# Rescheduling the per-head attention pipeline across the engines, with a fused lambda scaling of the second softmax map

A Trainium2 kernel in raw Bass, reviewed for correctness before it was run.

## The reference

~~~python
import math
import jax, jax.numpy as jnp
from jax import lax
import numpy as np
D_MODEL = 1024
BATCH = 1
SEQ = 512
DEPTH = 2
N_A = DEPTH // 2
N_B = DEPTH - N_A
CONV_WIDTH = 3
N_HEADS = 8
HEAD_DIM = 64
V_DIM = 2 * HEAD_DIM
D_FF = 4 * D_MODEL
Q_BLOCK = 128
EPS = 1e-6
NEG_INF = -1e30
kernel_name = "yoco_shortconv_diffattn_trunk"
def rms_norm(x, g):
    xf = x.astype(jnp.float32)
    y = xf * lax.rsqrt(jnp.mean(xf * xf, axis=-1, keepdims=True) + EPS)
    return (y * g.astype(jnp.float32)).astype(x.dtype)
def lambda_init_fn(layer_idx):
    return 0.8 - 0.6 * math.exp(-0.3 * layer_idx)
def short_conv_mixer(h, w_in, conv_w, w_out):
    bcv = h @ w_in
    b_gate, c_gate, v = jnp.split(bcv, 3, axis=-1)
    u = c_gate * v
    u = lax.conv_general_dilated(
        u, conv_w[:, None, :].astype(u.dtype),
        window_strides=(1,), padding=[(CONV_WIDTH - 1, 0)],
        dimension_numbers=("NWC", "WIO", "NWC"),
        feature_group_count=D_MODEL)
    return (b_gate * u) @ w_out
def squared_relu_mlp(h, w_up, w_down):
    a = jax.nn.relu(h @ w_up)
    return (a * a) @ w_down
def shared_kv(x, kv_norm, w_kv, k_norm):
    b, s, _ = x.shape
    kv = rms_norm(x, kv_norm) @ w_kv
    k = kv[..., :N_HEADS * 2 * HEAD_DIM].reshape(b, s, N_HEADS, 2, HEAD_DIM)
    k = rms_norm(k, k_norm)
    v = kv[..., N_HEADS * 2 * HEAD_DIM:].reshape(b, s, N_HEADS, V_DIM)
    return k, v
def diff_attention(h, k, v, w_q, q_norm, lq1, lk1, lq2, lk2, sub_norm, w_o, lam_init):
    b, s, _ = h.shape
    q = (h @ w_q).reshape(b, s, N_HEADS, 2, HEAD_DIM)
    q = rms_norm(q, q_norm)
    lam = (jnp.exp(jnp.sum(lq1.astype(jnp.float32) * lk1.astype(jnp.float32)))
           - jnp.exp(jnp.sum(lq2.astype(jnp.float32) * lk2.astype(jnp.float32)))
           + lam_init)
    scale = HEAD_DIM ** -0.5
    outs = []
    for i in range(s // Q_BLOCK):
        q_end = (i + 1) * Q_BLOCK
        qb = q[:, i * Q_BLOCK:q_end]
        kb = k[:, :q_end]
        vb = v[:, :q_end]
        sc = jnp.einsum('bqhcd,bkhcd->bhcqk', qb, kb,
                        preferred_element_type=jnp.float32) * scale
        q_pos = i * Q_BLOCK + jnp.arange(Q_BLOCK)
        k_pos = jnp.arange(q_end)
        causal = k_pos[None, :] <= q_pos[:, None]
        p = jax.nn.softmax(jnp.where(causal, sc, NEG_INF), axis=-1)
        a = p[:, :, 0] - lam * p[:, :, 1]
        outs.append(jnp.einsum('bhqk,bkhe->bqhe', a.astype(vb.dtype), vb))
    o = jnp.concatenate(outs, axis=1)
    o = rms_norm(o, sub_norm) * (1.0 - lam_init)
    return o.reshape(b, s, N_HEADS * V_DIM) @ w_o
def setup_inputs(seed: int = 0) -> dict:
    key = jax.random.key(seed)
    ks = jax.random.split(key, 24)
    f32 = jnp.float32
    def nrm(k, shape, scale):
        return jax.random.normal(k, shape, f32) * scale
    def gain(k, shape):
        return 1.0 + 0.02 * jax.random.normal(k, shape, f32)
    D = D_MODEL
    return {
        "x": jax.random.normal(ks[0], (BATCH, SEQ, D), f32),
        "a_norm": gain(ks[1], (N_A, D)),
        "a_w_in": nrm(ks[2], (N_A, D, 3 * D), D ** -0.5),
        "a_conv": nrm(ks[3], (N_A, CONV_WIDTH, D), CONV_WIDTH ** -0.5),
        "a_w_out": nrm(ks[4], (N_A, D, D), D ** -0.5),
        "kv_norm": gain(ks[5], (D,)),
        "w_kv": nrm(ks[6], (D, N_HEADS * 2 * HEAD_DIM + N_HEADS * V_DIM), D ** -0.5),
        "k_norm": gain(ks[7], (HEAD_DIM,)),
        "b_norm": gain(ks[8], (N_B, D)),
        "w_q": nrm(ks[9], (N_B, D, N_HEADS * 2 * HEAD_DIM), D ** -0.5),
        "q_norm": gain(ks[10], (N_B, HEAD_DIM)),
        "lam_q1": nrm(ks[11], (N_B, HEAD_DIM), 0.1),
        "lam_k1": nrm(ks[12], (N_B, HEAD_DIM), 0.1),
        "lam_q2": nrm(ks[13], (N_B, HEAD_DIM), 0.1),
        "lam_k2": nrm(ks[14], (N_B, HEAD_DIM), 0.1),
        "sub_norm": gain(ks[15], (N_B, V_DIM)),
        "w_o": nrm(ks[16], (N_B, N_HEADS * V_DIM, D), (N_HEADS * V_DIM) ** -0.5),
        "mlp_norm": gain(ks[17], (DEPTH, D)),
        "w_up": nrm(ks[18], (DEPTH, D, D_FF), D ** -0.5),
        "w_down": nrm(ks[19], (DEPTH, D_FF, D), D_FF ** -0.5),
    }
def reference(x, a_norm, a_w_in, a_conv, a_w_out, kv_norm, w_kv, k_norm,
              b_norm, w_q, q_norm, lam_q1, lam_k1, lam_q2, lam_k2, sub_norm,
              w_o, mlp_norm, w_up, w_down):
    k_sh = None
    v_sh = None
    for l in range(DEPTH):
        if l < N_A:
            x = x + short_conv_mixer(rms_norm(x, a_norm[l]), a_w_in[l],
                                     a_conv[l], a_w_out[l])
        else:
            j = l - N_A
            x = x + diff_attention(rms_norm(x, b_norm[j]), k_sh, v_sh, w_q[j],
                                   q_norm[j], lam_q1[j], lam_k1[j], lam_q2[j],
                                   lam_k2[j], sub_norm[j], w_o[j],
                                   lambda_init_fn(l))
        x = x + squared_relu_mlp(rms_norm(x, mlp_norm[l]), w_up[l], w_down[l])
        if l == N_A - 1:
            k_sh, v_sh = shared_kv(x, kv_norm, w_kv, k_norm)
    return x
_drawn_inputs = setup_inputs
def setup_inputs(seed=0):
    import zlib
    import numpy as np
    out = dict(_drawn_inputs(seed))
    spreads = {}
    factors = {'kv_norm': 6.849,
     'k_norm': 8.0,
     'b_norm': 8.0,
     'q_norm': 8.0,
     'lam_k1': 3.357,
     'lam_q2': 3.85,
     'lam_k2': 5.641,
     'sub_norm': 8.0,
     'mlp_norm': 2.83}
    for name, (base, spread) in spreads.items():
        noise = np.random.default_rng([zlib.crc32(name.encode()), seed]).standard_normal(out[name].shape)
        drawn = base * np.exp(spread * noise) if base else spread * noise
        out[name] = __import__('jax').numpy.asarray(drawn.astype(out[name].dtype))
    for name, factor in factors.items():
        out[name] = (out[name] * factor).astype(out[name].dtype)
    return out
~~~

## The kernel before

This version passed the check below.

Parts that the change does not touch are left out, as marked.

~~~python
import math
from contextlib import ExitStack
import concourse.bass as bass
from concourse import mybir
F32 = mybir.dt.float32
F32R = mybir.dt.float32r
BF16 = mybir.dt.bfloat16
ALU = mybir.AluOpType
ACT = mybir.ActivationFunctionType
AX_X = mybir.AxisListType.X
P = 128
T = 512
TB = T // P
D = 1024
KC = D // P
F = 4 * D
NQ = 4
H = 8
HD = 64
EPS = 1e-6
NEG = -1e30
LAM_INIT = 0.8 - 0.6 * math.exp(-0.3 * 1)
SLAB = 1024
RAW = 2
RING = 4
AHEAD = 2
ACC = 4
BC, STAT = 6, 7
B_Q, B_AT, B_O, B_BC = 4, 5, 6, 7
HEAD_AHEAD = 2
N_IN, N_OUT = 24, 8
S_IN = 0
S_OUT = S_IN + N_IN
S_MLP0 = S_OUT + N_OUT
S_V = S_MLP0 + NQ * 16
S_K = S_V + 8
S_Q = S_K + 8
S_WO = S_Q + H
S_MLP1 = S_WO + 8
S_END = S_MLP1 + NQ * 16
# ... lines 41 to 45 left out
def freed(n):
    if n >= S_WO and n < S_WO + 2:
        return n - 1
    if S_Q + 2 <= n < S_WO:
        return n - 1
    return n - RING + 1 if n >= RING else 0
def at_start(i):
    return isinstance(i, int) and i == 0
def heads(engine, head):
    head(0, 0, None, 1, 2)
# ... lines 56 to 61 left out
def build(nc, x, a_norm, a_w_in, a_conv, a_w_out, kv_norm, w_kv, k_norm, b_norm, w_q, q_norm,
          lam_q1, lam_k1, lam_q2, lam_k2, sub_norm, w_o, mlp_norm, w_up, w_down, out):
    with ExitStack() as ctx:
        def sb(name, shape, dt=F32):
            return ctx.enter_context(nc.sbuf_tensor(name, shape, dt))
        def sem(name):
            return ctx.enter_context(nc.semaphore(name))
# ... lines 69 to 84 left out
        mhalf = sb("mhalf", [P, 8])
        gains = sb("gains", [P, 5, KC])
        conv = sb("conv", [P, 3, KC])
        hg = sb("hg", [P, 3])
        hgs = sb("hgs", [P, 3])
        lamv = sb("lamv", [P, 4, HD])
        lamp = sb("lamp", [P, HD])
        lams = sb("lams", [P, 8])
        nms = sb("nms", [P, 4, TB])
        rcol = sb("rcol", [P, 4, TB])
        r2 = sb("r2", [P, TB])
        qms = sb("qms", [P, 2, 8])
        qpw = sb("qpw", [P, 8])
        oms = sb("oms", [P, 8])
        ors = sb("ors", [P, 8])
        nmax = sb("nmax", [P, 2, 2])
        rsum = sb("rsum", [P, 2, 2])
        rinv = sb("rinv", [P, 2, 2])
        lrin = sb("lrin", [P, 2])
        ps = ctx.enter_context(nc.psum_tensor("ps", [P, 8, T], F32))
        g_a, g_m0, g_m1, g_kv, g_b = range(5)
        mix = [work[:, i * T:(i + 1) * T] for i in range(7)]
        U0 = 2 * T
        sqb = [work[:, 6 * T - 1024 + i * T:6 * T - 1024 + (i + 1) * T] for i in range(2)]
        p_buf = [work[:, (4 + 2 * i) * T:(6 + 2 * i) * T].rearrange("p (c k) -> p c k", c=2) for i in range(2)]
        at_hi = [ah[:, 0, :].rearrange("p (j q) -> p j q", j=2), ah[:, 2:4, :].rearrange("p a (j q) -> p (a j) q", j=2)]
        at_lo = [ah[:, 1, :].rearrange("p (j q) -> p j q", j=2), ah[:, 4:6, :].rearrange("p a (j q) -> p (a j) q", j=2)]
        q_hi, q_lo = [ah[:, 6 + 2 * b, :] for b in range(2)], [ah[:, 7 + 2 * b, :] for b in range(2)]
        k_hi, k_lo = [ah[:, 10 + 2 * b, :] for b in range(2)], [ah[:, 11 + 2 * b, :] for b in range(2)]
        v_hi, v_lo = ah[:, 14, :].rearrange("p (t e) -> p t e", t=TB), ah[:, 15, :].rearrange("p (t e) -> p t e", t=TB)
        v_all = kv[:, 8:16, :].rearrange("p a b -> p (a b)").rearrange("p (t f) -> p t f", t=TB)
        x_tok = kv[:, 0:8, :].rearrange("p a b -> p (a b)").rearrange("p (t f) -> p t f", t=TB)
        raw_qk = [work[:, 0:T], work[:, 2 * T:3 * T]]
        sq_qk = [work[:, T:2 * T], work[:, 3 * T:4 * T]]
        o_sb, o_sq = work[:, 2 * T:3 * T], work[:, 3 * T:4 * T]
        h_of = [h1, h2, h1, h2, h1, h2, h1]
        s_x = [sem(f"s_x{t}") for t in range(TB)]
# ... lines 122 to 151 left out
        s_qbc = sem("s_qbc")
        s_qn = sem("s_qn")
        s_qhi = sem("s_qhi")
        s_qlo = sem("s_qlo")
# ... lines 156 to 159 left out
        s_exp = sem("s_exp")
        s_sc = sem("s_sc")
        s_at = sem("s_at")
        s_T = sem("s_T")
# ... lines 164 to 170 left out
        s_obc = sem("s_obc")
        s_on = sem("s_on")
        s_fT = sem("s_fT")
        s_fc = sem("s_fc")
# ... lines 175 to 224 left out
        def _(pool):
# ... lines 226 to 248 left out
            def head_scale(i, b, sq):
# ... lines 250 to 252 left out
                nc.gpsimd.tensor_tensor(sq.rearrange("p (t c d) -> p t c d", t=TB, c=2),
                                        qpw[:].rearrange("p (t c) -> p t c", c=2).unsqueeze(3).to_broadcast([P, TB, 2, HD]),
                                        rcol[:, NORM_B, :].unsqueeze(2).unsqueeze(3).to_broadcast([P, TB, 2, HD]),
                                        ALU.mult).then_inc(s_qrs, 1)
            def out_scale(h):
                pool.wait_ge(s_oms, h + 1)
# ... lines 259 to 262 left out
                nc.gpsimd.memset(t[b][:, j, 0:P].bitcast(F32), 0.0).then_inc(s_zero, 1)
            for i in range(H + 2):
                head_scale(i, i % 2, sq_qk[i % 2])
            def qk_lo(h, b, raw):
                pool.wait_ge(s_qhi, h * 2 + 1)
                nc.gpsimd.tensor_tensor(q_lo[b], raw, q_hi[b].bitcast(F32), ALU.subtract).then_inc(s_qlo, 1)
                pool.wait_ge(s_qhi, h * 2 + 2)
                nc.gpsimd.tensor_tensor(k_lo[b], kv[:, bass.ds(h, 1), :].rearrange("p a b -> p (a b)"), k_hi[b].bitcast(F32),
                                        ALU.subtract).then_inc(s_qlo, 1)
            def v_split(h):
                pool.wait_ge(s_vhi, h + 1)
                nc.gpsimd.tensor_tensor(v_lo, v_all[:, :, bass.ds(h * P, P)], v_hi.bitcast(F32), ALU.subtract).then_inc(s_vlo, 1)
            def out_lo(h):
                pool.wait_ge(s_hi, h + (8 * I_O + 1))
                nc.gpsimd.tensor_tensor(h2[:, 1, bass.ds(h, 1), :].rearrange("p a b -> p (a b)"), o_sb,
                                        h2[:, 0, bass.ds(h, 1), :].rearrange("p a b -> p (a b)").bitcast(F32),
                                        ALU.subtract).then_inc(s_lo, 1)
            def head(h, b, prev, nxt, far):
                if nxt is not None and not at_start(h):
                    qk_lo(nxt, 1 - b, raw_qk[0])
                v_split(h)
                if prev is not None:
                    out_scale(prev)
                    out_lo(prev)
                if far is not None:
                    head_scale(far + H, b, sq_qk[0])
            qk_lo(0, 0, raw_qk[0])
            qk_lo(1, 1, raw_qk[1])
            heads(pool, head)
            out_scale(H - 1)
            out_lo(H - 1)
            norm(NORM_M1)
        @block.tensor
        def _(pe):
            def wait_slab(n, off=0):
                pe.wait_ge(s_wlo, off + n + 1)
            def wait_acc(u, off=0):
                if u >= ACC:
                    pe.wait_ge(s_acc, off + u - ACC + 1)
            def product(bank, n, src, ks, wait_chunk=None, ks0=0, total=KC):
                s = slot(n)
                for k in ks:
                    if wait_chunk is not None:
                        wait_chunk(k)
                    for i, (w, half) in enumerate(((w_hi, 0), (w_hi, 1), (w_lo, 0))):
                        last = nc.tensor.matmul(ps[:, bank, :], w[:, s, k * P:(k + 1) * P], src(half, k),
                                                start=(k == 0 and i == 0), stop=(k == total - 1 and i == 2))
                return last
            def operand(i):
# ... lines 312 to 350 left out
            def mlp(layer, base, ubase, inp, norm):
                def quarter(q, first=False, last=False):
                    for j in range(8):
                        wait_acc(ubase + j, q * 16)
                        wait_slab(base + j, q * 16)
                        product((ubase + j) % ACC, base + j, operand(inp), range(KC),
                                chunks_of(inp) if first and j == 0 else None).then_inc(s_used, 1)
                        if first and j == 0:
                            norm_sums(norm)
                        if first and j == 1:
                            norm_spread(norm)
                    for m in range(8):
# ... lines 363 to 366 left out
                        product((ubase + m) % ACC, base + 8 + m, lambda half, k: ah[:, 8 * half + k, :],
                                range(KC), act_chunk if m == 0 else None).then_inc(s_used, 1)
                        if last and layer == 1 and m >= 1:
                            final(m - 1)
                    if last and layer == 1:
                        final(KC - 1)
                quarter(0, first=True)
# ... lines 374 to 384 left out
            for g in range(2):
                for kk in range(4):
# ... lines 387 to 389 left out
                    for t in range(TB):
                        if kk == 0:
                            wait_acc(U_V + 4 * g + t)
                        for k2 in range(2):
                            k = 2 * kk + k2
                            if g == 0 and t == 0:
                                pe.wait_ge(s_lo, 8 * I_KV + k + 1)
                            for i, (half, w) in enumerate(((0, w_hi), (0, w_lo), (1, w_hi))):
                                last = nc.tensor.matmul(ps[:, (U_V + t) % ACC, :], h2[:, half, k, t * P:(t + 1) * P],
                                                        w[:, s, k2 * T:(k2 + 1) * T],
                                                        start=(k == 0 and i == 0), stop=(k == KC - 1 and i == 2))
                    last.then_inc(s_used, 1)
                    if g == 0 and kk == 0:
                        norm_sums(NORM_B)
            def head_sums(i, sq, bank, at):
                pe.wait_ge(s_qsq, i + 1)
                if not at_start(i):
                    pe.wait_ge(s_qms, i * 2)
                for t in range(TB):
                    last = nc.tensor.matmul(ps[:, bank, at + 2 * t:at + 2 * t + 2], sq[:, t * P:(t + 1) * P], comp2[:],
                                            start=True, stop=True)
                last.then_inc(s_qst, 1)
            def head_spread(i, sq, bank):
                pe.wait_ge(s_qrs, i * 2 + 2)
                if not at_start(i):
                    pe.wait_ge(s_qn, i)
                spread(bank, lambda t: sq[:, t * P:(t + 1) * P], s_qbc)
            for i in range(H + 2):
                wait_acc(U_K + i)
                wait_slab(S_K + i)
                inp = I_KV if i < H else I_Q
                product((U_K + i) % ACC, S_K + i, operand(inp), range(0, 4), chunks_of(I_Q) if i == H else None)
                if i >= 1:
                    head_sums(i - 1, sq_qk[(i - 1) % 2], STAT, 0)
                product((U_K + i) % ACC, S_K + i, operand(inp), range(4, KC), chunks_of(I_Q) if i == H else None).then_inc(s_used, 1)
                if i >= 1:
                    head_spread(i - 1, sq_qk[(i - 1) % 2], BC)
            head_sums(H + 1, sq_qk[1], STAT, 0)
            head_spread(H + 1, sq_qk[1], BC)
            pe.wait_ge(s_qn, H + 2)
            pe.wait_ge(s_acc, U_WO)
            def scores(h, i, b):
                if i == 0:
                    pe.wait_ge(s_qlo, h * 2 + 2)
                if not (at_start(h) and i < 2):
                    pe.wait_ge(s_exp, h * 8 + 2 * (i - 1))
                kw = max((i + 1) * P, 2 * P)
# ... lines 437 to 444 left out
            def weights_T(h, i):
                pe.wait_ge(s_at, h * 4 + i + 1)
                if not (at_start(h) and i == 0):
                    pe.wait_ge(s_Thi, h * 4 + i)
                    pe.wait_ge(s_Tlo, h * 4 + i)
# ... lines 450 to 452 left out
            def values(h, p):
                pe.wait_ge(s_Thi, h * 4 + 2 * p + 2)
                pe.wait_ge(s_Tlo, h * 4 + 2 * p + 2)
                if p == 0:
                    pe.wait_ge(s_vlo, h + 1)
                    if not at_start(h):
                        pe.wait_ge(s_oc, h * 2)
                nj = 2 * p + 2
                for j in range(nj):
                    for i, (v, a) in enumerate(((v_hi, at_hi), (v_hi, at_lo), (v_lo, at_hi))):
                        last = nc.tensor.matmul(ps[:, B_O, p * 256:(p + 1) * 256], v[:, j, :], a[p][:, j, :],
                                                start=(j == 0 and i == 0), stop=(j == nj - 1 and i == 2))
                last.then_inc(s_pv, 1)
            def out_sums(h):
                pe.wait_ge(s_oc, h * 2 + 2)
                for t in range(TB):
                    last = nc.tensor.matmul(ps[:, B_BC, 2 * t:2 * t + 2], o_sq[:, t * P:(t + 1) * P], ones2[:],
                                            start=True, stop=True)
                last.then_inc(s_ost, 1)
            def out_spread(h):
                pe.wait_ge(s_ors, h + 1)
                spread(B_BC, lambda t: ors[:, 2 * t:2 * t + 1].to_broadcast([P, P]), s_obc)
            def project(h, b, ks):
                if 0 in ks:
                    pe.wait_ge(s_wlo, h + (S_Q + 1))
                    if not (isinstance(h, int) and h == HEAD_AHEAD):
                        pe.wait_ge(s_qms, h * 2 + 2 * H)
                return product(B_Q, S_Q + b, operand(I_Q), ks)
            def head(h, b, prev, nxt, far):
                scores(h, 1, b)
                if prev is not None:
                    values(prev, 1)
                if far is not None:
                    project(far, b, range(0, 4))
                weights_T(h, 0)
                scores(h, 2, b)
                if prev is not None:
                    if nxt is not None:
                        pe.wait_ge(s_qn, nxt + (H + 1))
                    out_sums(prev)
                if far is not None:
                    project(far, b, range(4, KC)).then_inc(s_used, 1)
                weights_T(h, 1)
                scores(h, 3, b)
                if prev is not None:
                    out_spread(prev)
                weights_T(h, 2)
                values(h, 0)
                if far is not None:
                    pe.wait_ge(s_qc, far + (H + 1))
                    head_sums(far + H, sq_qk[0], B_Q, 8)
                if nxt is not None:
                    scores(nxt, 0, 1 - b)
                if far is not None:
                    if prev is not None:
                        pe.wait_ge(s_on, prev + 1)
                    head_spread(far + H, sq_qk[0], B_BC)
                weights_T(h, 3)
            scores(0, 0, 0)
            heads(pe, head)
            values(H - 1, 1)
            pe.wait_ge(s_on, H - 1)
            out_sums(H - 1)
            out_spread(H - 1)
            for m in range(KC):
                dense(S_WO + m, U_WO + m, I_O, m == 0)
            mlp(1, S_MLP1, U_MLP1, I_M1, NORM_M1)
        @block.scalar
        def _(act):
            with nc.allow_non_contiguous_dma(reason="gains: one float a feature"):
                def par(dst, src):
                    act.dma_start(dst, src).then_inc(s_par, 16)
                par(gains[:, g_a, :], a_norm.rearrange("l (k p) -> p (l k)", p=P))
                par(gains[:, g_m0:g_m1 + 1, :], mlp_norm.rearrange("l (k p) -> p l k", p=P))
                par(gains[:, g_kv, :], kv_norm.rearrange("(k p) -> p k", p=P))
# ... lines 528 to 562 left out
            act.wait_ge(s_cst, 7)
            nc.scalar.activation(lams[:, 2:4], lams[:, 0:2], ACT.Exp).then_inc(s_lam, 1)
            for n in range(N_IN):
                split(n + AHEAD)
# ... lines 567 to 577 left out
            def mlp(layer, base, ubase, count, after):
                def quarter(q, first=False, last=False):
                    for j in range(8):
                        split(base + j + AHEAD, q * 16)
                        if first and j == 0:
                            pass
                        if first and j == 1:
                            row_scales(count)
                        for jj in ((0, 1) if j == 1 else () if j == 0 else (j,)):
                            act.wait_ge(s_r, q * 8 + (32 * layer + jj + 1))
                            nc.scalar.activation(ah[:, jj, :], mix[jj % 2], ACT.Square).then_inc(s_ahi, 1)
                    for m in range(8):
                        n = base + 8 + m + AHEAD
                        if not (last and n + q * 16 >= S_END):
                            split(n, q * 16)
                        if last:
# ... lines 594 to 611 left out
            for i in range(H + 2):
                if i != H:
                    split(S_K + i + AHEAD - (i > H))
                square_qk(i, raw_qk[i % 2], sq_qk[i % 2], i + 1)
            def copy_q(h):
                act.wait_ge(s_used, h + (S_Q + 1))
                act.wait_ge(s_qhi, h * 2)
                act.wait_ge(s_qlo, h * 2)
                nc.scalar.activation(raw_qk[0], ps[:, B_Q, :], ACT.Copy).then_inc(s_qc, 1)
                act.wait_ge(s_qbc, h + H)
                nc.scalar.activation(sq_qk[0], ps[:, B_Q, :], ACT.Square).then_inc(s_qsq, 1)
            def split_qk(h, b, raw):
                act.wait_ge(s_qn, h + (H + 1))
                nc.scalar.activation(q_hi[b], raw, ACT.Copy).then_inc(s_qhi, 1)
                nc.scalar.activation(k_hi[b], kv[:, bass.ds(h, 1), :].rearrange("p a b -> p (a b)"), ACT.Copy).then_inc(s_qhi, 1)
            act.wait_ge(s_used, S_V)
            split_qk(0, 0, raw_qk[0])
            split_qk(1, 1, raw_qk[1])
            def exps(h, i):
                act.wait_ge(s_mx, h * 4 + i + 1)
                if not (at_start(h) and i < 2):
                    act.wait_ge(s_T, h * 4 + i - 1)
                kw = (i + 1) * P
                for c in range(2):
                    nc.scalar.activation(p_buf[i % 2][:, c, 0:kw], ps[:, 2 * (i % 2) + c, 0:kw], ACT.Exp,
                                         bias=nmax[:, i % 2, c:c + 1], accum_out=rsum[:, i % 2, c:c + 1]).then_inc(s_exp, 1)
            def weights_hi(h, i):
                act.wait_ge(s_T, h * 4 + i + 1)
                if not at_start(h):
                    act.wait_ge(s_pv, h * 2 + i // 2 - 1)
                nc.scalar.activation(at_hi[i // 2][:, 0:i + 1, (i % 2) * P:(i % 2 + 1) * P],
                                     ps[:, B_AT, 0:(i + 1) * P].rearrange("p (j q) -> p j q", j=i + 1), ACT.Copy).then_inc(s_Thi, 1)
            def v_split(h):
                if not at_start(h):
                    act.wait_ge(s_pv, h * 2)
                nc.scalar.activation(v_hi, v_all[:, :, bass.ds(h * P, P)], ACT.Copy).then_inc(s_vhi, 1)
            def copy_o(h):
                act.wait_ge(s_pv, h * 2 + 2)
                if at_start(h):
                    act.wait_ge(s_qlo, 4)
                    act.wait_ge(s_qbc, H + 2)
                else:
                    act.wait_ge(s_hi, h + 8 * I_O)
                    act.wait_ge(s_lo, h + 8 * I_O)
                    act.wait_ge(s_ost, h)
                nc.scalar.activation(o_sb, ps[:, B_O, :], ACT.Copy).then_inc(s_oc, 1)
                nc.scalar.activation(o_sq, ps[:, B_O, :], ACT.Square).then_inc(s_oc, 1)
            def out_hi(h):
                act.wait_ge(s_on, h + 1)
                nc.scalar.activation(h2[:, 0, bass.ds(h, 1), :].rearrange("p a b -> p (a b)"), o_sb, ACT.Copy).then_inc(s_hi, 1)
            def next_slab(h, b):
                n = S_Q + HEAD_AHEAD + 1 + b
                off = h - b
                act.wait_ge(s_raw[n % RAW], off * 8 + 16 * (n // RAW + 1))
                act.wait_ge(s_used, off + n - 1)
                nc.scalar.activation(w_hi[:, n % 2, :], w_raw[:, n % RAW, :], ACT.Copy).then_inc(s_whi, 1)
            def head(h, b, prev, nxt, far):
                exps(h, 1)
                if prev is not None:
                    copy_o(prev)
                    if nxt is not None:
                        split_qk(nxt, 1 - b, raw_qk[0])
                weights_hi(h, 0)
                exps(h, 2)
                v_split(h)
                if nxt is not None:
                    next_slab(h, b)
                weights_hi(h, 1)
                exps(h, 3)
                if far is not None:
                    copy_q(far)
                weights_hi(h, 2)
                if nxt is not None:
                    exps(nxt, 0)
                if prev is not None:
                    out_hi(prev)
                weights_hi(h, 3)
            exps(0, 0)
            heads(act, head)
            copy_o(H - 1)
            out_hi(H - 1)
            for m in range(KC):
                split(S_WO + m + AHEAD)
                act.wait_ge(s_acc, U_WO + m + 1)
                chunk_hi(I_M1, m, g_m1)
                square(NORM_M1, m)
            def after1(m):
                if m >= 1:
                    copy_out(m - 1)
            def copy_out(m):
                act.wait_ge(s_fT, m + 1)
                nc.scalar.activation(kv[:, m, :], ps[:, BC + m % 2, :], ACT.Copy).then_inc(s_fc, 1)
            mlp(1, S_MLP1, U_MLP1, 3, after1)
            copy_out(KC - 1)
        @block.vector
        def _(dve):
            V = nc.vector
# ... lines 709 to 717 left out
            def chunk_lo(i, m, g):
                dve.wait_ge(s_hi, 8 * i + m + 1)
                V.scalar_tensor_tensor(h_of[i][:, 1, m, :], xT[:, m, :], gains[:, g, m:m + 1],
                                       h_of[i][:, 0, m, :].bitcast(F32), ALU.mult, ALU.subtract).then_inc(s_lo, 1)
            def residual(n, u, m, off=0):
                dve.wait_ge(s_used, off + n + 1)
                V.tensor_tensor(xT[:, m, :], ps[:, u % ACC, :], xT[:, m, :], ALU.add).then_inc(s_acc, 1)
            def mean_squares(i):
                dve.wait_ge(s_nst, i + 1)
                V.tensor_scalar(nms[:, i, :], ps[:, STAT, 0:2 * TB].rearrange("p (t c) -> p t c", c=2)[:, :, 0], 1.0 / D, EPS,
                                ALU.mult, ALU.add).then_inc(s_nms, 1)
            V.memset(ones2[:], 1.0).then_inc(s_cst, 1)
            V.memset(comp2[:], 0.0).then_inc(s_cst, 1)
# ... lines 731 to 749 left out
            for i in range(2):
                V.tensor_tensor_reduce(out=lamp[:], in0=lamv[:, 2 * i, :], in1=lamv[:, 2 * i + 1, :], scale=1.0, scalar=0.0,
                                       op0=ALU.mult, op1=ALU.add, accum_out=lams[:, i:i + 1]).then_inc(s_cst, 1)
                dve.wait_ge(s_cst, 6 + i)
            for i, c in enumerate((HD ** -0.5, 1.0, 1.0 - LAM_INIT)):
                V.tensor_scalar(hgs[:, i:i + 1], hg[:, i:i + 1], c, None, ALU.mult).then_inc(s_cst, 1)
            dve.wait_ge(s_lam, 1)
            V.tensor_tensor(lams[:, 4:5], lams[:, 3:4], lams[:, 2:3], ALU.subtract).then_inc(s_cst, 1)
            dve.wait_ge(s_cst, 11)
            V.tensor_scalar(lams[:, 5:6], lams[:, 4:5], -LAM_INIT, None, ALU.add).then_inc(s_cst, 1)
            mean_squares(NORM_A)
            cr, u, t0, br = mix[0], work[:, U0:U0 + T + 2], mix[1], mix[4]
            for n in range(N_IN):
# ... lines 763 to 768 left out
                if n % 3 == 0:
                    V.tensor_tensor(cr, acc, rB[:], ALU.mult).then_inc(s_acc, 1)
                    dve.wait_ge(s_acc, n + 1)
                    mix_step(V.tensor_tensor(cr, cr, rB[:], ALU.mult))
                elif n % 3 == 1:
                    V.tensor_tensor(u[:, 2:T + 2], acc, cr, ALU.mult).then_inc(s_acc, 1)
                    dve.wait_ge(s_acc, n + 1)
                    mix_step(V.tensor_scalar(t0, u[:, 0:T], conv[:, 0, j:j + 1], None, ALU.mult))
                    mix_step(V.scalar_tensor_tensor(t0, u[:, 1:T + 1], conv[:, 1, j:j + 1], t0, ALU.mult, ALU.add))
                    mix_step(V.scalar_tensor_tensor(t0, u[:, 2:T + 2], conv[:, 2, j:j + 1], t0, ALU.mult, ALU.add))
                else:
                    V.tensor_tensor(br, acc, rB[:], ALU.mult).then_inc(s_acc, 1)
                    dve.wait_ge(s_acc, n + 1)
                    if j >= 2:
                        dve.wait_ge(s_hi, 8 * I_Z + j - 1)
                    z = mix[5 + j % 2]
                    V.tensor_tensor(z, br, t0, ALU.mult).then_inc(s_mix, 9 * (j + 1) - mixed[0])
                    mixed[0] = 9 * (j + 1)
                    dve.wait_ge(s_mix, mixed[0])
# ... lines 788 to 794 left out
            def mlp(layer, base, ubase, norm, scales, after):
                def unit(j, q):
                    c = 32 * layer + j + 1
                    dve.wait_ge(s_used, q * 16 + base + j + 1)
                    if not (at_start(q) and layer == 0 and j < 2):
                        dve.wait_ge(s_ahi, q * 8 + c - 2)
                    V.scalar_tensor_tensor(mix[j % 2], ps[:, (ubase + j) % ACC, :], 0.0, rB[:], ALU.max, ALU.mult).then_inc(s_r, 1)
                    dve.wait_ge(s_r, q * 8 + c)
                    V.tensor_tensor(mix[2], mix[j % 2], mix[j % 2], ALU.mult).then_inc(s_acc, 1)
                    dve.wait_ge(s_acc, q * 16 + ubase + j + 1)
                    dve.wait_ge(s_ahi, q * 8 + c)
                    V.tensor_tensor(ah[:, 8 + j, :], mix[2], ah[:, j, :].bitcast(F32), ALU.subtract).then_inc(s_alo, 1)
                def quarter(q, first=False, last=False):
                    for j in range(8):
                        split(base + j + AHEAD, q * 16)
                        if first and j == 0:
                            mean_squares(norm)
                        if first and j == 1:
                            dve.wait_ge(s_rB, scales)
                        for jj in ((0, 1) if j == 1 else () if j == 0 else (j,)):
                            unit(jj, q)
                    for m in range(8):
                        n = base + 8 + m
                        if not (last and n + AHEAD + q * 16 >= S_END):
                            split(n + AHEAD, q * 16)
                        residual(n, ubase + 8 + m, m, q * 16)
# ... lines 821 to 830 left out
            for n in range(8):
# ... lines 832 to 835 left out
                if n % 4 == 3:
# ... lines 837 to 839 left out
                    for t in range(TB):
                        V.tensor_scalar(v_all[:, t, g * T:(g + 1) * T], ps[:, (U_V + t) % ACC, :], rcol[:, NORM_B, t:t + 1], None,
                                        ALU.mult).then_inc(s_acc, 1)
            V.scalar_tensor_tensor(r2[:], rcol[:, NORM_B, :], 1.0 / HD, rcol[:, NORM_B, :], ALU.mult, ALU.mult).then_inc(s_cst, 1)
            dve.wait_ge(s_cst, 13)
            def head_ms(i, b, bank, at):
                dve.wait_ge(s_qst, i + 1)
                if not (isinstance(i, int) and i < 2):
                    dve.wait_ge(s_qrs, i * 2 - 3)
                V.tensor_tensor(qms[:, b, :].rearrange("p (t c) -> p t c", c=2),
                                ps[:, bank, at:at + 8].rearrange("p (t c) -> p t c", c=2),
                                r2[:].unsqueeze(2).to_broadcast([P, TB, 2]), ALU.mult).then_inc(s_qms, 1)
                dve.wait_ge(s_qms, i * 2 + 1)
                V.tensor_scalar(qms[:, b, :], qms[:, b, :], EPS, None, ALU.add).then_inc(s_qms, 1)
            def k_norm_step(i):
                dve.wait_ge(s_qbc, i + 1)
                V.scalar_tensor_tensor(kv[:, i, :] if i < H else raw_qk[i % 2], raw_qk[i % 2], hgs[:, 1:2] if i < H else hgs[:, 0:1],
                                       ps[:, BC, :], ALU.mult, ALU.mult).then_inc(s_qn, 1)
            for i in range(H + 2):
                if i != H:
                    split(S_K + i + AHEAD - (i > H))
                if i >= 1:
                    head_ms(i - 1, (i - 1) % 2, STAT, 0)
                dve.wait_ge(s_used, S_K + i + 1)
                if i >= 2:
                    dve.wait_ge(s_qn, i - 1)
                V.tensor_copy(raw_qk[i % 2], ps[:, (U_K + i) % ACC, :]).then_inc(s_acc, 1)
                dve.wait_ge(s_acc, U_K + i + 1)
                V.memset(lamp[:, 0:1], 0.0).then_inc(s_qc, 1)
                if i >= 1:
                    k_norm_step(i - 1)
            head_ms(H + 1, 1, STAT, 0)
            k_norm_step(H + 1)
            def normalise_q(i):
                dve.wait_ge(s_qbc, i + 1)
                V.scalar_tensor_tensor(raw_qk[0], raw_qk[0], hgs[:, 0:1], ps[:, B_BC, :], ALU.mult, ALU.mult).then_inc(s_qn, 1)
            def row_max(h, i):
                b = i % 2
                kw = (i + 1) * P
                dve.wait_ge(s_S, h * 4 + i + 1)
                if not (at_start(h) and i < 2):
                    dve.wait_ge(s_exp, h * 8 + 2 * i - 2)
                V.tensor_reduce(nmax[:, b, :], ps[:, 2 * b:2 * b + 2, 0:kw], AX_X, ALU.max, negate=True).then_inc(s_mx, 1)
            def weights(h, i):
                b = i % 2
                kw = (i + 1) * P
                p1, p2 = p_buf[b][:, 0, 0:kw], p_buf[b][:, 1, 0:kw]
                dve.wait_ge(s_exp, h * 8 + 2 * i + 2)
                V.reciprocal(rinv[:, b, :], rsum[:, b, :]).then_inc(s_sc, 1)
                dve.wait_ge(s_sc, h * 12 + 3 * i + 1)
                V.tensor_tensor(lrin[:, b:b + 1], rinv[:, b, 1:2], lams[:, 5:6], ALU.mult).then_inc(s_sc, 1)
                dve.wait_ge(s_sc, h * 12 + 3 * i + 2)
                V.tensor_scalar(p2, p2, lrin[:, b:b + 1], None, ALU.mult).then_inc(s_sc, 1)
                dve.wait_ge(s_sc, h * 12 + 3 * i + 3)
                V.scalar_tensor_tensor(p1, p1, rinv[:, b, 0:1], p2, ALU.mult, ALU.add).then_inc(s_at, 1)
            def weights_lo(h, i):
                dve.wait_ge(s_Thi, h * 4 + i + 1)
                cols = slice((i % 2) * P, (i % 2 + 1) * P)
                V.tensor_tensor(at_lo[i // 2][:, 0:i + 1, cols], ps[:, B_AT, 0:(i + 1) * P].rearrange("p (j q) -> p j q", j=i + 1),
                                at_hi[i // 2][:, 0:i + 1, cols].bitcast(F32), ALU.subtract).then_inc(s_Tlo, 1)
            def out_ms(h):
                dve.wait_ge(s_ost, h + 1)
                if not at_start(h):
                    dve.wait_ge(s_ors, h)
                V.tensor_scalar(oms[:], ps[:, B_BC, 0:8], 1.0 / P, EPS, ALU.mult, ALU.add).then_inc(s_oms, 1)
            def out_norm(h):
                dve.wait_ge(s_obc, h + 1)
                V.scalar_tensor_tensor(o_sb, o_sb, hgs[:, 2:3], ps[:, B_BC, :], ALU.mult, ALU.mult).then_inc(s_on, 1)
            def next_slab(h, b):
                n = S_Q + HEAD_AHEAD + 1 + b
                dve.wait_ge(s_whi, h + (n - b + 1))
                V.tensor_tensor(w_lo[:, n % 2, :], w_raw[:, n % RAW, :], w_hi[:, n % 2, :].bitcast(F32),
                                ALU.subtract).then_inc(s_wlo, 1)
            def head(h, b, prev, nxt, far):
                weights(h, 0)
                row_max(h, 1)
                weights_lo(h, 0)
                weights(h, 1)
                row_max(h, 2)
                if prev is not None:
                    out_ms(prev)
                if nxt is not None:
                    next_slab(h, b)
                weights_lo(h, 1)
                weights(h, 2)
                row_max(h, 3)
                if prev is not None:
                    out_norm(prev)
                weights_lo(h, 2)
                if far is not None:
                    head_ms(far + H, b, B_Q, 8)
                weights(h, 3)
                if nxt is not None:
                    row_max(nxt, 0)
                if far is not None:
                    normalise_q(far + H)
                weights_lo(h, 3)
            row_max(0, 0)
            heads(dve, head)
            out_ms(H - 1)
            out_norm(H - 1)
            for m in range(KC):
                split(S_WO + m + AHEAD)
                residual(S_WO + m, U_WO + m, m)
                dve.wait_ge(s_acc, U_WO + m + 1)
                chunk_lo(I_M1, m, g_m1)
            mlp(1, S_MLP1, U_MLP1, NORM_M1, 3, lambda m: None)
_INS = ["x", "a_norm", "a_w_in", "a_conv", "a_w_out", "kv_norm", "w_kv", "k_norm", "b_norm", "w_q", "q_norm",
        "lam_q1", "lam_k1", "lam_q2", "lam_k2", "sub_norm", "w_o", "mlp_norm", "w_up", "w_down"]
def kernel(**inputs):
    import numpy as np
    import concourse.bacc as bacc
    from concourse.bass_utils import run_bass_kernel_spmd
    nc = bacc.Bacc("TRN2", target_bir_lowering=False, num_devices=1)
    arrays, args = {}, []
    for name in _INS:
        a = np.ascontiguousarray(inputs[name])
        arrays[f"in_{name}"] = a
        args.append(nc.dram_tensor(f"in_{name}", a.shape, mybir.dt.from_np(a.dtype), kind="ExternalInput").ap())
    out = nc.dram_tensor("out_x", (1, T, D), F32, kind="ExternalOutput").ap()
# ... lines 960 to 963 left out
~~~

## The change

The change reorders each head's work so that the score and softmax chain is held up less by the query normalisation and the output normalisation. The broadcast and normalisation of a projected query move from the end of one head into the middle of the next, and the previous head's output normalisation moves later. The bank wait for that broadcast now sits inside `head_spread`. On VectorE the reciprocal sum and lambda are applied to the second map by one `tensor_scalar` with two scalars, which drops `lrin` and one step per query block.

~~~diff
--- before.py
+++ after.py
@@ -99,9 +99,8 @@
         ors = sb("ors", [P, 8])
         nmax = sb("nmax", [P, 2, 2])
         rsum = sb("rsum", [P, 2, 2])
         rinv = sb("rinv", [P, 2, 2])
-        lrin = sb("lrin", [P, 2])
         ps = ctx.enter_context(nc.psum_tensor("ps", [P, 8, T], F32))
         g_a, g_m0, g_m1, g_kv, g_b = range(5)
         mix = [work[:, i * T:(i + 1) * T] for i in range(7)]
         U0 = 2 * T
@@ -277,16 +276,17 @@
                 nc.gpsimd.tensor_tensor(h2[:, 1, bass.ds(h, 1), :].rearrange("p a b -> p (a b)"), o_sb,
                                         h2[:, 0, bass.ds(h, 1), :].rearrange("p a b -> p (a b)").bitcast(F32),
                                         ALU.subtract).then_inc(s_lo, 1)
             def head(h, b, prev, nxt, far):
-                if nxt is not None and not at_start(h):
-                    qk_lo(nxt, 1 - b, raw_qk[0])
-                v_split(h)
                 if prev is not None:
                     out_scale(prev)
-                    out_lo(prev)
+                    if nxt is not None:
+                        qk_lo(nxt, 1 - b, raw_qk[0])
+                v_split(h)
                 if far is not None:
                     head_scale(far + H, b, sq_qk[0])
+                if prev is not None:
+                    out_lo(prev)
             qk_lo(0, 0, raw_qk[0])
             qk_lo(1, 1, raw_qk[1])
             heads(pool, head)
             out_scale(H - 1)
@@ -409,8 +409,10 @@
                     last = nc.tensor.matmul(ps[:, bank, at + 2 * t:at + 2 * t + 2], sq[:, t * P:(t + 1) * P], comp2[:],
                                             start=True, stop=True)
                 last.then_inc(s_qst, 1)
             def head_spread(i, sq, bank):
+                if not isinstance(i, int) or i >= H + 2:
+                    pe.wait_ge(s_on, i - (H + 1))
                 pe.wait_ge(s_qrs, i * 2 + 2)
                 if not at_start(i):
                     pe.wait_ge(s_qn, i)
                 spread(bank, lambda t: sq[:, t * P:(t + 1) * P], s_qbc)
@@ -487,27 +489,26 @@
                 weights_T(h, 0)
                 scores(h, 2, b)
                 if prev is not None:
                     if nxt is not None:
-                        pe.wait_ge(s_qn, nxt + (H + 1))
-                    out_sums(prev)
+                        head_spread(nxt + H, sq_qk[0], B_BC)
                 if far is not None:
                     project(far, b, range(4, KC)).then_inc(s_used, 1)
                 weights_T(h, 1)
                 scores(h, 3, b)
                 if prev is not None:
-                    out_spread(prev)
+                    if nxt is not None:
+                        pe.wait_ge(s_qn, nxt + (H + 1))
+                    out_sums(prev)
                 weights_T(h, 2)
                 values(h, 0)
+                if nxt is not None:
+                    scores(nxt, 0, 1 - b)
+                if prev is not None:
+                    out_spread(prev)
                 if far is not None:
                     pe.wait_ge(s_qc, far + (H + 1))
                     head_sums(far + H, sq_qk[0], B_Q, 8)
-                if nxt is not None:
-                    scores(nxt, 0, 1 - b)
-                if far is not None:
-                    if prev is not None:
-                        pe.wait_ge(s_on, prev + 1)
-                    head_spread(far + H, sq_qk[0], B_BC)
                 weights_T(h, 3)
             scores(0, 0, 0)
             heads(pe, head)
             values(H - 1, 1)
@@ -668,25 +669,25 @@
             def head(h, b, prev, nxt, far):
                 exps(h, 1)
                 if prev is not None:
                     copy_o(prev)
-                    if nxt is not None:
-                        split_qk(nxt, 1 - b, raw_qk[0])
                 weights_hi(h, 0)
                 exps(h, 2)
-                v_split(h)
                 if nxt is not None:
                     next_slab(h, b)
+                v_split(h)
                 weights_hi(h, 1)
                 exps(h, 3)
-                if far is not None:
-                    copy_q(far)
+                if prev is not None and nxt is not None:
+                    split_qk(nxt, 1 - b, raw_qk[0])
                 weights_hi(h, 2)
                 if nxt is not None:
                     exps(nxt, 0)
+                if far is not None:
+                    copy_q(far)
+                weights_hi(h, 3)
                 if prev is not None:
                     out_hi(prev)
-                weights_hi(h, 3)
             exps(0, 0)
             heads(act, head)
             copy_o(H - 1)
             out_hi(H - 1)
@@ -885,13 +886,11 @@
                 kw = (i + 1) * P
                 p1, p2 = p_buf[b][:, 0, 0:kw], p_buf[b][:, 1, 0:kw]
                 dve.wait_ge(s_exp, h * 8 + 2 * i + 2)
                 V.reciprocal(rinv[:, b, :], rsum[:, b, :]).then_inc(s_sc, 1)
-                dve.wait_ge(s_sc, h * 12 + 3 * i + 1)
-                V.tensor_tensor(lrin[:, b:b + 1], rinv[:, b, 1:2], lams[:, 5:6], ALU.mult).then_inc(s_sc, 1)
-                dve.wait_ge(s_sc, h * 12 + 3 * i + 2)
-                V.tensor_scalar(p2, p2, lrin[:, b:b + 1], None, ALU.mult).then_inc(s_sc, 1)
-                dve.wait_ge(s_sc, h * 12 + 3 * i + 3)
+                dve.wait_ge(s_sc, h * 8 + 2 * i + 1)
+                V.tensor_scalar(p2, p2, rinv[:, b, 1:2], lams[:, 5:6], ALU.mult, ALU.mult).then_inc(s_sc, 1)
+                dve.wait_ge(s_sc, h * 8 + 2 * i + 2)
                 V.scalar_tensor_tensor(p1, p1, rinv[:, b, 0:1], p2, ALU.mult, ALU.add).then_inc(s_at, 1)
             def weights_lo(h, i):
                 dve.wait_ge(s_Thi, h * 4 + i + 1)
                 cols = slice((i % 2) * P, (i % 2 + 1) * P)
@@ -915,25 +914,25 @@
                 row_max(h, 1)
                 weights_lo(h, 0)
                 weights(h, 1)
                 row_max(h, 2)
-                if prev is not None:
-                    out_ms(prev)
                 if nxt is not None:
                     next_slab(h, b)
                 weights_lo(h, 1)
                 weights(h, 2)
                 row_max(h, 3)
                 if prev is not None:
-                    out_norm(prev)
+                    if nxt is not None:
+                        normalise_q(nxt + H)
+                    out_ms(prev)
                 weights_lo(h, 2)
-                if far is not None:
-                    head_ms(far + H, b, B_Q, 8)
                 weights(h, 3)
                 if nxt is not None:
                     row_max(nxt, 0)
                 if far is not None:
-                    normalise_q(far + H)
+                    head_ms(far + H, b, B_Q, 8)
+                if prev is not None:
+                    out_norm(prev)
                 weights_lo(h, 3)
             row_max(0, 0)
             heads(dve, head)
             out_ms(H - 1)
~~~

## The check

The check is the build for the chip, then a run in the instruction-level simulator with its race detector on. The run must end, and the outputs must be finite and agree with the reference within bounds. The ways it can end:

A. it passes
B. a data race: two accesses to the same memory (SBUF, PSUM or DRAM) that nothing orders, a PSUM bank conflict among them
C. a semaphore race: a wait that different increments can meet, or an increment or clear that is not ordered with a wait and can change what the wait sees
D. deadlock or hang: instructions wait on each other for ever, whether the build finds the cycle, the simulator stops, or the run times out
E. NaN or inf turns up in an output or on the way
F. wrong values: finite, but they differ from the reference by more than the check allows
G. a read of memory that was never written or still holds another tile's data, or an access out of bounds
H. the build refuses the kernel: no space, an operand or instruction that the hardware rules do not allow, or a check of the builder such as low-precision accumulation
I. the chip stops the program with an error

## The review, before the run

**Scaling in `weights`.** Each call now increments `s_sc` twice (reciprocal, `tensor_scalar`), so a head adds 8. The waits `h * 8 + 2 * i + 1` and `+ 2` match this over four blocks. Both [P, 1] scalars are fp32, so they share a dtype. `(p2*r)*lam` replaces `p2*(r*lam)`, which is only a rounding difference. `rsum` is still rewritten only after `s_T`, which follows `s_at`. Safe.

**Head 0.** It has `prev=None`, so no moved spread or output step runs. PE issues `scores(1,0)`, needing `s_qlo >= 4` and `s_exp >= 6`; both are met. ScalarE runs `exps(1,0)` and then `copy_q(2)`, which feeds `head_sums(10)`. VectorE reaches `head_ms(10)` after `row_max(1,0)`. The chain has no cycle and leaves `s_on` at 0.

**Reused buffers.**
- `raw_qk[0]`: `copy_q(far)` waits `s_qlo >= 2*far`, which covers `qk_lo(nxt)`. Safe.
- `sq_qk[0]`: the Square waits `s_qbc >= far + H`, so the spread of `nxt` has read it. Safe.
- `B_Q`: `project` waits `s_qms`, and `head_sums` waits `s_qsq`. Safe.
- `o_sb`, `o_sq`: `copy_o` still waits on `s_hi`, `s_lo` and `s_ost`. For head 0 it waits on `s_qlo` and `s_qbc`. Safe.

**Bank `B_BC`.** Within a head the new order is: query spread, `normalise_q`, `out_sums(prev)`, `out_ms`, `out_spread(prev)`, `out_norm(prev)`. `out_sums` waits `s_qn >= nxt + (H + 1)`, and `out_spread` waits `s_ors`. The query spread must wait until the last reader from the previous head has finished. In head h that reader is `out_norm(h-2)`, which ran in head h-1.

**The doubtful wait.** `head_spread` has `pe.wait_ge(s_on, i - (H + 1))`. `s_on` rises once per `out_norm`: `out_norm(k)` brings it to k+1, as `out_hi`'s wait `h + 1` and the tail's `pe.wait_ge(s_on, H - 1)` confirm. Head h calls `head_spread(nxt + H, ...)`, so i = h+1+H and the wait is `s_on >= h`. That asks for `out_norm(h-1)`, which is `out_norm(prev)` of the same head.

With numbers, head 1 has prev=0 and nxt=2, so i=10. The guard `i >= H + 2` is true and PE waits `s_on >= 1`.
- VectorE raises `s_on` to 1 in `out_norm(0)`, after `dve.wait_ge(s_obc, 1)`.
- `s_obc` comes from `out_spread(0)`, which PE issues later in head 1, behind the blocked wait.
- VectorE also runs `normalise_q(10)` before `out_norm(0)`. It waits `s_qbc >= 11`, which is the spread PE has not issued.

Both paths close a cycle. The rest stops behind it. PE never issues `weights_T(1,1)`, so ScalarE stops in `weights_hi(1,1)` and VectorE in `weights_lo(1,1)`. GpSimd stops in `out_scale(0)`, waiting on `s_oms`.

No earlier value can satisfy the wait. The calls in the K phase use i from 0 to 9 and skip it. A head held in a loop register gives the same `s_on >= h`. The bank needed `s_on >= h - 1`, which is `i - (H + 2)`. The old code waited `prev + 1` just before the spread, but there it stood after `out_spread(prev)` in PE's order. The spread has moved ahead of `out_spread`, and the threshold did not drop by one with it.

**Anything sooner?** The build sees legal operands and shapes. Every access before the stall keeps its old guard: `values(0,1)`, the first half of `project(3)` (`s_qms >= 22`, supplied by `head_ms(10)`), `copy_o(0)`, and `next_slab`, now ahead of `v_split`. No race was found before head 1 stops.

The place that deserves least trust is the `s_on` wait in `head_spread`.

Chances: A 2%, B 2%, C 1%, D 93%, E 0.3%, F 0.7%, G 0.3%, H 0.5%, I 0.2%.

Forecast: D.

## The result

The version deadlocked.

~~~text
DeadlockException: Deadlock detected!
simulate(): machine quiescent with 16 timeline(s) still parked — deadlock:
  core 0 I-304: parked on SemWait { wait: SyncWait { sync_type: semaphore, id: 108, ant_name: Some("s_wlo"), wait_mode: sem_ge_imm, wait_value: Some(118), wait_reg: None }, receive_overhead_ns: 0 }
  core 0 I-3851: parked on SemWait { wait: SyncWait { sync_type: semaphore, id: 155, ant_name: Some("s_on"), wait_mode: sem_ge_imm, wait_value: Some(1), wait_reg: None }, receive_overhead_ns: 12 }
  core 0 I-640: parked on SemWait { wait: SyncWait { sync_type: semaphore, id: 152, ant_name: Some("s_oms"), wait_mode: sem_ge_imm, wait_value: Some(1), wait_reg: None }, receive_overhead_ns: 35 }
  core 0 I-642: parked on DeviceAcquire { device: Engine { engine: Pool, component: WAIT_STAGE }, role: OTHER, parts: DeviceParts { mask: 65535, mode: 0 } }
  core 0 I-644: parked on DeviceAcquire { device: Engine { engine: Pool, component: WAIT_STAGE }, role: OTHER, parts: DeviceParts { mask: 65535, mode: 0 } }
  core 0 I-646: parked on DeviceAcquire { device: Engine { engine: Pool, component: WAIT_STAGE }, role: OTHER, parts: DeviceParts { mask: 65535, mode: 0 } }
  core 0 I-648: parked on DeviceAcquire { device: Engine { engine: Pool, component: WAIT_STAGE }, role: OTHER, parts: DeviceParts { mask: 65535, mode: 0 } }
  core 0 I-650: parked on DeviceAcquire { device: Engine { engine: Pool, component: WAIT_STAGE }, role: OTHER, parts: DeviceParts { mask: 65535, mode: 0 } }
  core 0 I-652: parked on DeviceAcquire { device: Engine { engine: Pool, component: WAIT_STAGE }, role: OTHER, parts: DeviceParts { mask: 65535, mode: 0 } }
  core 0 I-654: parked on DeviceAcquire { device: Engine { engine: Pool, component: WAIT_STAGE }, role: OTHER, parts: DeviceParts { mask: 65535, mode: 0 } }
  core 0 I-6800: parked on SemWait { wait: SyncWait { sync_type: semaphore, id: 146, ant_name: Some("s_T"), wait_mode: sem_ge_imm, wait_value: Some(6), wait_reg: None }, receive_overhead_ns: 4 }
  core 0 I-8491: parked on SemWait { wait: SyncWait { sync_type: semaphore, id: 147, ant_name: Some("s_Thi"), wait_mode: sem_ge_imm, wait_value: Some(6), wait_reg: None }, receive_overhead_ns: 7 }
  core 0 I-8493: parked on DeviceAcquire { device: Engine { engine: DVE, component: WAIT_STAGE }, role: OTHER, parts: DeviceParts { mask: 65535, mode: 0 } }
  core 0 I-8495: parked on DeviceAcquire { device: Engine { engine: DVE, component: WAIT_STAGE }, role: OTHER, parts: DeviceParts { mask: 65535, mode: 0 } }
[cut]
~~~

## The repair

A later version passed the same check. Against the failing version:

~~~diff
--- before.py
+++ after.py
@@ -271,23 +271,23 @@
             def v_split(h):
                 pool.wait_ge(s_vhi, h + 1)
                 nc.gpsimd.tensor_tensor(v_lo, v_all[:, :, bass.ds(h * P, P)], v_hi.bitcast(F32), ALU.subtract).then_inc(s_vlo, 1)
             def out_lo(h):
                 pool.wait_ge(s_hi, h + (8 * I_O + 1))
                 nc.gpsimd.tensor_tensor(h2[:, 1, bass.ds(h, 1), :].rearrange("p a b -> p (a b)"), o_sb,
                                         h2[:, 0, bass.ds(h, 1), :].rearrange("p a b -> p (a b)").bitcast(F32),
                                         ALU.subtract).then_inc(s_lo, 1)
             def head(h, b, prev, nxt, far):
+                v_split(h)
                 if prev is not None:
                     out_scale(prev)
                     if nxt is not None:
                         qk_lo(nxt, 1 - b, raw_qk[0])
-                v_split(h)
                 if far is not None:
                     head_scale(far + H, b, sq_qk[0])
                 if prev is not None:
                     out_lo(prev)
             qk_lo(0, 0, raw_qk[0])
             qk_lo(1, 1, raw_qk[1])
             heads(pool, head)
             out_scale(H - 1)
             out_lo(H - 1)
@@ -404,20 +404,20 @@
             def head_sums(i, sq, bank, at):
                 pe.wait_ge(s_qsq, i + 1)
                 if not at_start(i):
                     pe.wait_ge(s_qms, i * 2)
                 for t in range(TB):
                     last = nc.tensor.matmul(ps[:, bank, at + 2 * t:at + 2 * t + 2], sq[:, t * P:(t + 1) * P], comp2[:],
                                             start=True, stop=True)
                 last.then_inc(s_qst, 1)
             def head_spread(i, sq, bank):
-                if not isinstance(i, int) or i >= H + 2:
-                    pe.wait_ge(s_on, i - (H + 1))
+                if not isinstance(i, int) or i > H + 2:
+                    pe.wait_ge(s_on, i - (H + 2))
                 pe.wait_ge(s_qrs, i * 2 + 2)
                 if not at_start(i):
                     pe.wait_ge(s_qn, i)
                 spread(bank, lambda t: sq[:, t * P:(t + 1) * P], s_qbc)
             for i in range(H + 2):
                 wait_acc(U_K + i)
                 wait_slab(S_K + i)
                 inp = I_KV if i < H else I_Q
                 product((U_K + i) % ACC, S_K + i, operand(inp), range(0, 4), chunks_of(I_Q) if i == H else None)
~~~

## Which parts matter

Each of these was run through the same check:

- only the part of the repair at lines 280 to 280 (from `if prev is not None:`) of the failing version: failed with a data race ("RaceCondition: Single-core race (core 0) / WRITE(ah) without proper synchronization with prior op WRITE(ah) which is Pool instruction #69, but this WRITE is only synchronized with Pool instructions through #66. / Prior Instruction I-634 :  PL TensorTensor wait:S[s_vhi]>=1 out=[dt.float32r@ah_set+7680:[[8192, 128], [1, 512]]] in=[dt.float32@kv_set+4096:[[8192, 128], [1024, 4], [1, 128]], dt.float32@ah_set+7168:[[8192, 128], [1, 512]]] op=AluOpType.subtract  update:S[s_vlo]++1")
- only the part of the repair at lines 284 to 284 (from `v_split(h)`) of the failing version: deadlocked, as before
- only the part of the repair at lines 413 to 414 (from `if not isinstance(i, int) or i >= H + 2:`) of the failing version: passed the check

## Why

**The fault.** The cause is the pair of lines added to `head_spread`:

`if not isinstance(i, int) or i >= H + 2:`
`pe.wait_ge(s_on, i - (H + 1))`

In the old code head h spread `far + H`, so i was h + 2 + H, and its wait `prev + 1` equalled h, which is `i - (H + 2)`. The change spreads the same i one head later and raises the threshold by one.

**Code order.** On TensorE, inside one head, `head_spread(nxt + H, sq_qk[0], B_BC)` stands after `scores(h, 2, b)`. Behind it come `weights_T(h, 1)`, `out_sums(prev)`, `values(h, 0)` and `out_spread(prev)`. On VectorE, `weights_lo(h, 1)` stands before `normalise_q(nxt + H)`, then `out_ms(prev)`, and later `out_norm(prev)`.

**Who waits for whom.** In head 1, prev is 0, nxt is 2 and i is 10, so TensorE waits for `s_on >= 1`. Only `out_norm(0)` supplies it. That needs `s_obc` from `out_spread(0)`, which stands behind the wait on TensorE.

The message agrees:
- I-3851 is parked on `s_on` at 1. The only other wait on `s_on` at 1 in the printed code is ScalarE's `out_hi(0)`, which stands behind ScalarE's own parked wait.
- `s_T` at 6 is `weights_hi(1, 1)`: 1 * 4 + 1 + 1. `weights_T(1, 1)` was never issued.
- `s_Thi` at 6 is `weights_lo(1, 1)`, held by that ScalarE step.
- `s_oms` at 1 is `out_scale(0)` on GpSimd. `out_ms(0)` lies behind VectorE's stop.
- `s_wlo` at 118 is a consequence. Head 1's `next_slab` brings the count to 117, and head 2 would bring 118. Its issuing code is left out.

**The repair.** The run of lines 413 to 414 alone passed, so the guard `i > H + 2` with `i - (H + 2)` is sufficient. In head h, from head 2 on, it asks for `s_on >= h - 1`, meaning `out_norm(h-2)`. VectorE issues that in head h-1, after it gets `out_spread(h-2)`, which TensorE issues in head h-1 too. Both lie earlier in code order, so the cycle is gone.

It is a cure and not a silencing. `out_norm(h-2)` is the last VectorE reader of `B_BC` before this spread. The next use, `out_sums(prev)`, is still held by `pe.wait_ge(s_qn, nxt + (H + 1))`. The race detector accepted it.

**Lines with nothing to do with the fault.** The move of `v_split(h)` on GpSimd is not needed. Its two single-part runs are halves of one move, so they say little about the move:
- Insertion alone calls `v_split` twice per head. The race names a write at `ah_set+7680`, which is `ah[:, 15, :]`, or `v_lo`, by an instruction waiting for `s_vhi>=1`. That fits two unordered writes in head 0.
- Deletion alone leaves no call of GpSimd's `v_split`, so nothing raises `s_vlo` for `values`. It deadlocked, but its message is not shown, so where it stopped is not settled.

The fused scaling with its new `s_sc` counts and the reordering on ScalarE and VectorE remain in the passing run, so they are not at fault. Why `v_split` was moved, and whether it saves time, the evidence does not settle.

## On a chip

On a chip the kernel would hang as well and the execute would end in a timeout, because the wait and its only supply form a closed cycle in the code. The Trainium skill's "Debugging Trainium Hangs" lists an unsatisfiable set of semaphore waits as a cause of kernel hangs. No chip run is shown.

## The review in hindsight

The review was right in letter and in cause. The deciding step was to turn i back into a head number: "Head h calls `head_spread(nxt + H, ...)`, so i = h+1+H and the wait is `s_on >= h`." It then found `out_spread(0)`, which the producer of that value needs, behind the wait on the same engine. Its predicted stops in `weights_hi(1,1)`, `weights_lo(1,1)` and `out_scale(0)` match the parked `s_T` 6, `s_Thi` 6 and `s_oms` 1. The threshold it named, `i - (H + 2)`, is the one in the part that passed alone.

One gap is real but did not matter. The change placed `v_split` on GpSimd behind `out_scale(prev)` and `qk_lo`, while `values(h, 0)` waits for `s_vlo`. The review never traced that order past the stall. It closes without a cycle: `out_sums(prev)` precedes `values(h, 0)` on TensorE, so `out_ms(prev)` can proceed, and the query spread that feeds `split_qk` precedes both. The passing run of lines 413 to 414 kept that order.

## What to carry to other kernels

When an instruction moves to another trip of a pipelined loop, recompute each wait threshold from its new place, and compare old and new for the same index. For each moved wait, name the increment that meets it and follow its inputs back. If no other increment can meet the wait and any of those inputs is issued later on the waiting engine, the kernel deadlocks, even if the guard names the right buffer. When a repair contains a move, test the insertion and the deletion together, since either half alone makes a different program.
